# A change to a kernel

A Trainium2 kernel in raw Bass. Each change is traced through the code before it is run; then its result is given, and at the end why.

## The inputs

From the reference program:

~~~python
D_MODEL = 1024
BATCH = 1
SEQ = 512
DEPTH = 1
POOL_WINDOWS = (2, 4, 8, 16)
N_POOL_GROUPS = len(POOL_WINDOWS)
POOL_WIDTH = D_MODEL
POOL_GROUP = POOL_WIDTH // N_POOL_GROUPS
HEAD_DIM = 64
N_Q_HEADS = D_MODEL // HEAD_DIM
N_KV_HEADS = 2
GQA_GROUP = N_Q_HEADS // N_KV_HEADS
WINDOW = 128
BLOCK = 128
ROPE_DIM = HEAD_DIM // 4
ROPE_THETA = 500000.0
Q_WIDTH = N_Q_HEADS * HEAD_DIM
KV_WIDTH = N_KV_HEADS * HEAD_DIM
D_FF = 2816
CONV_WIDTH = 3
EPS = 1e-6
IN_WIDTH = POOL_WIDTH + Q_WIDTH + 2 * KV_WIDTH + 2 * D_MODEL
N_META = 16
GRID_W = 64
DN_HEADS = 4
DN_HEAD_DIM = 128
DN_WIDTH = DN_HEADS * DN_HEAD_DIM
DN_CHUNK = 64
CONV_W = 5
AT_Q_HEADS = 8
AT_KV_HEADS = 2
AT_HEAD_DIM = 64
AT_WIDTH = AT_Q_HEADS * AT_HEAD_DIM
AT_KV_WIDTH = AT_KV_HEADS * AT_HEAD_DIM
Q_BLOCK = 128
ROPE_THETA_2 = 10000.0
ROPE_AXIS_DIM = AT_HEAD_DIM // 2
D_FF_2 = 4 * D_MODEL
MIX_WIDTH = DN_WIDTH + AT_WIDTH
IN_COLS = 4 * DN_WIDTH + 4 * DN_HEADS + AT_WIDTH + 2 * AT_KV_WIDTH
def setup_inputs(seed=0):
    out = dict(first_inputs(seed))
    for name, value in second_inputs(seed + 1).items():
        if name != "x":
            out[name + "_2"] = value
    return out
def setup_inputs(seed=0):
    import zlib
    import numpy as np
    out = dict(_drawn_inputs(seed))
    spreads = {}
    factors = {'q_norm': 8.0,
     'k_norm': 8.0,
     'sinks': 53.69,
     'conv_b': 3.098,
     'dn_out_norm_2': 11.736,
     'q_norm_2': 24.29,
     'k_norm_2': 24.654,
     'norm_mix_pre_2': 2.869,
     'norm_mix_post_2': 4.116,
     'norm_mlp_pre_2': 15.132,
     'norm_mlp_post_2': 57.929}
    for name, (base, spread) in spreads.items():
        noise = np.random.default_rng([zlib.crc32(name.encode()), seed]).standard_normal(out[name].shape)
        drawn = base * np.exp(spread * noise) if base else spread * noise
        out[name] = __import__('jax').numpy.asarray(drawn.astype(out[name].dtype))
    for name, factor in factors.items():
        out[name] = (out[name] * factor).astype(out[name].dtype)
    return out
~~~

## The kernel

This version passes the check below. Parts that the changes do not touch are left out, as marked.

~~~python
from contextlib import ExitStack
import concourse.bass as bass
import numpy as np
from concourse import mybir
P = 128
F32 = mybir.dt.float32
F32R = mybir.dt.float32r
I32 = mybir.dt.int32
ALU = mybir.AluOpType
ACT = mybir.ActivationFunctionType
AX = mybir.AxisListType.X
T = 512
META = 16
L = META + T
HALF = L // 2
D = 1024
KT = D // P
EPS = 1e-6
FF = 2816
FT = FF // P
FF2 = 4 * D
FT2 = FF2 // P
NB = T // P
NLEV = 6
# ... lines 25 to 36 left out
U_DOWN2 = U_UP2 + FT2
N_UNITS = U_DOWN2 + FT2
assert N_UNITS % 4 == 0 and U_OUT2 % 4 == 0
# ... lines 40 to 53 stand in the diff
for _n, _w in _C:
    COFF[_n] = NCST
    NCST += _w
NC1 = P + 256 + 64 + 1
NC2 = 2 * L
def constants():
    eye = np.eye(P, dtype=np.float32)
    i = np.arange(P)
    c = np.zeros((P, NCST), np.float32)
    def put(name, a):
        c[:, COFF[name]:COFF[name] + a.shape[1]] = a
    put("ident", eye)
    put("blk64", (i[:, None] // 64 == i[None, :] // 64).astype(np.float32))
    put("swap", (i[:, None] == (i[None, :] + 64) % P).astype(np.float32))
    rot2 = np.zeros((P, P), np.float32)
# ... lines 69 to 73 left out
    put("rot2", rot2)
    put("upto_f", (i[:, None] <= i[None, :]).astype(np.float32))
    put("upto_b", (i[:, None] >= i[None, :]).astype(np.float32))
    lev = []
    for n in range(NLEV + 1):
        b = 1 << n
        row, col = i[:, None] // b, i[None, :] // b
        lev.append(((row % 2 == 1) & (col == row - 1)).astype(np.float32))
    put("lev_f", np.concatenate([m.T for m in lev], 1))
# ... lines 83 to 92 stand in the diff
            c1[m + 8, m] = -1.0
        elif m % 64 < 16:
            c1[m - 8, m] = 1.0
# ... lines 96 to 100 left out
    inv = np.float32(500000.0) ** (-np.arange(0, 16, 2, dtype=np.float32) / np.float32(16))
    c1[:, NC1 - 1] = np.where(i % 64 < 16, inv[i % 8], 0.0)
    t = np.arange(T)
    freqs = np.float32(10000.0) ** (-np.arange(16, dtype=np.float32) / np.float32(16))
    ang = np.zeros((P, L), np.float32)
    for m in range(P):
        x = (t // 64 if m % 64 < 32 else t % 64).astype(np.float32)
        ang[m, META:] = x * freqs[m % 16]
    return c, c1, np.concatenate([np.cos(ang), np.sin(ang)], 1).astype(np.float32)
def wait(eng, sem, value):
    if isinstance(value, int) and value <= 0:
        return
    eng.wait_ge(sem, value)
PE_M = ["A", "T", "P1", "XY1", "P2", "XY2", "P3", "XY3", "KV", "VN", "OS"]
DVE_M = ["D", "E", "X", "XY1", "XY2", "XY3", "KV", "O"]
ACT_M = ["E", "P1", "P2", "P3", "VN"]
PE_R = ["A", "T"] + [f"{s}{n}" for n in range(1, 7) for s in ("P", "XY")] + ["KV", "KS", "VN", "OS"]
DVE_R = ["D", "E", "X"] + [f"XY{n}" for n in range(1, 7)] + ["KV", "R", "O"]
ACT_R = ["E"] + [f"P{n}" for n in range(1, 7)] + ["VN"]
# ... lines 120 to 123 left out
pe_at, dve_at, act_at = _stage(PE_M, PE_R), _stage(DVE_M, DVE_R), _stage(ACT_M, ACT_R)
# ... lines 125 to 139 left out
    def settle(self):
        self.eng.wait_ge(self.sem, self.base + self.n)
def build(nc, w_stream, w_ba, x_t, vec, cst, cst1, cst2, pos, out):
    ctx = ExitStack()
    with ctx:
# ... lines 145 to 148 left out
        ps = ctx.enter_context(nc.psum_tensor("ps", [P, 8, 512], F32))
# ... lines 150 to 152 left out
        xT = sb("xT", [P, KT, L])
        h_hi = sb("h_hi", [P, KT, L], F32R)
# ... lines 155 to 157 left out
        C = sb("C", [P, NCST])
        V = sb("V", [P, NV])
        ones = sb("ones", [P, P])
        AC = 22080
        arena = sb("arena", [P, AC])
        def cst_ap(name, w=P, at=0):
            return C[:, COFF[name] + at:COFF[name] + at + w]
        def vcol(name, i=0):
            return V[:, VOFF[name] + i:VOFF[name] + i + 1]
# ... lines 167 to 190 left out
        rope_c, rope_s = ar(T), ar(T)
# ... lines 192 to 195 left out
        rs, rinv, t1, t2 = ar(2, T), ar(T), ar(T), ar(T)
        ang, nrd, ab = t1, t2, rinv
# ... lines 198 to 208 left out
        n_sq = nrm(2, L)
        n_h = nrm(2, L)
        n_rs = arena[:, AC - 5 * L:AC - 4 * L]
        n_ri = arena[:, AC - 6 * L:AC - 5 * L]
# ... lines 213 to 216 left out
        DQ, DK, DV = ar(4, L), ar(4, L), ar(4, L)
        DZ = ar(4, T)
        AQ = ar(4, T)
        OD = ar(4, T)
        G, BETA, BH, NBE, KD, EGL, GCC = (ar(5, 8) for _ in range(7))
# ... lines 222 to 229 left out
        s5 = OD[:, 0:2, :].rearrange("p a b -> p (a b)")[:, 0:L]
        pp = [ar(640), ar(640)]
        sq2, val2, root2 = [s5, pp[0][:, 0:L]], [e5, pp[1][:, 0:L]], [r5, i5]
        ppT = OD[:, 2:4, :].rearrange("p a b -> p (a b)")[:, 0:640].rearrange("p (a b) -> p a b", b=P)
# ... lines 234 to 239 stand in the diff
        rb = ar(4, T)
        F2 = arena[:, 0:8 * T].rearrange("p (a b) -> p a b", b=T)
        bat = x5[0:16, 1, 0:L]
        wba32 = n_sq.rearrange("p a b -> p (a b)")[:, 0:KT * 16].rearrange("p (a b) -> p a b", b=16)
# ... lines 244 to 247 left out
        names = ("z_tanh z_done att_hi att_ready ba_rows bat_ready pool_step act_step dve_step act_up dve_up tile_read qk_side qk_sqrt qk_dve kb_done kb_ready v_turned v_ready "
                 "rope_ready pads_ready win_ready pg_ready pm_read sq_ready sq_used rs_ready hn_ready hi_ready h_ready x_ready "
                 "s_ready s_read mx_ready exp_ready p_ready pT_ready pT_copied pv_done o_read gp_done "
                 "up_act up_read m1_ready silu_ready relu_ready ms_hi ms_ready m2_ready f2_ready "
                 "ba_split ba_done t2_read k2_act k2_side k2_sqrt k2_dve kb2_done kb2_ready v2_turned v2_ready "
                 "dn_act dn_dve dn_c c_act dn_sq dn_ss dn_sqrt dn_ready "
                 "s2_ready mx2_ready e2_ready p2_ready pT2_ready pT2_copied o2_done o2_read "
                 "ba_ready gc_done tab_ready on_sq on_ss on_rs mix_read "
                 "v_loaded c_loaded x_loaded misc_loaded c2_loaded ba_loaded ones_ready out_done fold_ready").split()
        S = {n: sem(n) for n in names}
        dn_pe = [sem(f"dn_pe{i}") for i in range(2)]
        dn_v = [sem(f"dn_v{i}") for i in range(2)]
        dn_a = [sem(f"dn_a{i}") for i in range(2)]
        dn_p = [sem(f"dn_p{i}") for i in range(2)]
        def rounds(u, i=0):
            return u // 4 + i + 1
        def parts_before(n):
            return 8 * n - (4 if n > 4 else 0)
# ... lines 266 to 273 left out
        def ds(i, n=1):
            return slice(i, i + n) if isinstance(i, int) else bass.ds(i, n)
        REAL = slice(META, L)
        halves = [slice(0, HALF), slice(HALF, L)]
# ... lines 278 to 286 stand in the diff
                        sp.wait_ge(split_done[j - 2], i + 1)
                    elif not isinstance(i, int) or i > 0:
                        sp.wait_ge(split_done[j + 2], i)
# ... lines 290 to 297 stand in the diff
            N_FIRST = -(-U_AT2 // 4)
            rep(sp, N_FIRST, load)
            sp.wait_ge(S["h_ready"], 32)
            sp.dma_start(arena[:, p4 + 2 * L + 640:p4 + 4 * L + 640], cst2).then_inc(S["c2_loaded"], 16)
            sp.dma_start(wba32, w_ba).then_inc(S["ba_loaded"], 16)
            with sp.Fori(N_FIRST, N_UNITS // 4, 1) as i:
                load(i)
            for f in range(KT):
                sp.wait_ge(S["x_ready"], 24 + f + 1)
                sp.dma_start(out[:, f, :], xT[:, f, REAL]).then_inc(S["out_done"], 16)
            sp.wait_ge(S["out_done"], 16 * KT)
        @block.gpsimd
        def _(pool):
            def split(i):
                for j in range(4):
                    pool.wait_ge(raw_ready[j % 2], 16 * (2 * i + j // 2 + 1))
                    if not isinstance(i, int) or i > 0:
                        pool.wait_ge(unit_done[j], i)
                    pool.nop(nofuse=True)
                    pool.wait_ge(S["ones_ready"], 1)
                    pool.tensor_scalar(w_hi[j][:], raw[j % 2][:], 1.0, 1.0, ALU.mult, ALU.mult).then_inc(S["pool_step"], 1)
                    pool.wait_ge(S["pool_step"], 4 * i + j + 1)
                    pool.tensor_tensor(w_lo[j][:], raw[j % 2][:], w_hi[j][:], ALU.subtract).then_inc(split_done[j], 1)
            n = U_OUT2 // 4 + 1
            rep(pool, n, split)
            if True:
                if True:
                    for st, d, name in in_order([], [f"EM{n}" for n in range(1, NLEV + 1)]):
# ... lines 326 to 328 left out
                        pool.wait_ge(dn_v[d], dve_at(st, "E"))
                        if lev > 1:
                            pool.wait_ge(dn_pe[d], pe_at(st, f"P{lev - 1}"))
                        pool.tensor_tensor(b["EM"], b["AT"], m.unsqueeze(1).to_broadcast([P, 4, P]), ALU.mult).then_inc(dn_p[d], 1)
            with pool.Fori(n, N_UNITS // 4, 1) as i:
                split(i)
        @block.scalar
        def _(act):
            step = Steps(act, S["act_step"])
            def a(o, i, f, **kw):
                return nc.scalar.activation(o, i, f, **kw)
            def square(n, f, src, cols):
                wait(act, S["sq_used"], 8 * n + f - 1)
                a(n_sq[:, f % 2, 0:cols], src, ACT.Square).then_inc(S["sq_ready"], 1)
            def inverse_root(src, tmp, dst, scale, bias, done):
                step(a(tmp, src, ACT.Ln, scale=scale, bias=bias))
                step.settle()
                a(dst, tmp, ACT.Exp, scale=-0.5).then_inc(done, 1)
            def log_set():
                act.preload_act_table_set("natural_log_exp_and_others")
            def root(n, src, w, load=True):
# ... lines 350 to 371 stand in the diff
            def qk_in(t, n, u, gain):
                product(act, u)
                wait(act, S["qk_side"], t - 1)
                wait(act, S["qk_dve"], t - 1)
                if t == 0:
                    act.wait_ge(S["rope_ready"], 4)
                a(sqb[:, t % 2, :], ps[:, n % 2, :], ACT.Square)
# ... lines 379 to 385 stand in the diff
            a(vT, ps[:, 1, :], ACT.Copy).then_inc(S["tile_read"], 1)
            qk_root(0)
            for t in range(1, 9):
                qk_in(t, 9 + t, U_Q + t - 1, vcol("q_norm"))
                if t == 1:
                    act.wait_ge(S["kb_done"], 1)
                    a(KB, ps[:, 6, :], ACT.Copy).then_inc(S["kb_ready"], 1)
                    act.wait_ge(S["v_turned"], 1)
                    a(vtok.rearrange("p a b -> p (a b)"), ps[:, 7, :], ACT.Copy).then_inc(S["v_ready"], 1)
# ... lines 395 to 397 left out
            def pooled_out(k):
                product(act, U_PM + k)
                for j in range(4):
                    a(U[:, 4 * k + j, REAL], ps[:, 2 + j, :], ACT.Copy, scale=vcol("pool_scale", 4 * k + j)).then_inc(S["pm_read"], 1)
            def gate(i):
# ... lines 403 to 407 left out
                if i < 8:
                    a(GA[:, i, :], ps[:, i % 2, :], ACT.Tanh, scale=0.5, bias=vcol("b_gate", 8 + i)).then_inc(S["tile_read"], 1)
                else:
                    wait(act, S["gp_done"], i - 9)
                    a(tg[:, i % 2, :], ps[:, i % 2, :], ACT.Tanh, scale=0.5, bias=vcol("b_gate", i - 8)).then_inc(S["tile_read"], 1)
# ... lines 413 to 423 left out
            def turned(n):
# ... lines 425 to 428 left out
                a(pT[:, 1, :], ps[:, 5, :], ACT.Copy).then_inc(S["pT_copied"], 1)
# ... lines 430 to 442 left out
            def up(i):
                for h in range(2):
                    j = 2 * i + h
                    for e, dst in ((0, cg), (1, cv)):
# ... lines 447 to 452 left out
                        a(dst[:, h, :], ps[:, q, :], ACT.Identity, scale=V[:, ds(j + VOFF["conv_w"] + 2 * 2 * FT + e * FT)],
                          bias=V[:, ds(j + VOFF["conv_b"] + e * FT)]).then_inc(S["up_act"], 1)
# ... lines 455 to 457 left out
            def m_high(src, n0, cnt):
                def body(i):
                    for j in range(4):
# ... lines 461 to 465 left out
                        a(g_hi[:, j, :], src[:, ds(k), :].rearrange("p a b -> p (a b)"), ACT.Copy).then_inc(S["ms_hi"], 1)
# ... lines 467 to 473 left out
            for j in range(2):
                act.wait_ge(unit_done[(us + j) % 4], ring_before(us, j, 5))
                a(g_hi[:, j, :], M1[:, 20 + j, :], ACT.Copy).then_inc(S["ms_hi"], 1)
# ... lines 477 to 480 left out
            high(3, slice(0, L))
            act.wait_ge(S["ba_loaded"], 16)
            act.wait_ge(S["ba_split"], 1)
            a(wba_hi[:, :, 0:16], wba32, ACT.Copy).then_inc(S["ba_split"], 1)
            def two(t, n=0):
                return ps[:, 2 * (t % 2):2 * (t % 2) + 2, 0:HALF]
            def flat(x):
                return x.rearrange("p (a b) -> p a b", a=2)
            def k2_in(t, n, u, gain):
# ... lines 490 to 494 left out
                a(flat(sq2[t % 2]), two(n), ACT.Square)
                a(flat(val2[t % 2]), two(n), ACT.Copy, scale=gain).then_inc(S["t2_read"], 1)
# ... lines 497 to 503 stand in the diff
            k2_root(0)
            k2_in(1, 2, U_AT2 + 2, vcol("q_norm2"))
            act.wait_ge(S["kb2_done"], 1)
            a(flat(AKB), ps[:, 4:6, 0:HALF], ACT.Copy).then_inc(S["kb2_ready"], 1)
            act.wait_ge(S["v2_turned"], 1)
            a(avtok[:, 0:4, :].rearrange("p a b -> p (a b)"), ps[:, 6, :], ACT.Copy)
            a(avtok[:, 4, :], ps[:, 7, 0:P], ACT.Copy).then_inc(S["v2_ready"], 1)
            for t in range(1, 4):
                k2_in(t + 1, t + 2, U_AT2 + 2 + t, vcol("q_norm2"))
                k2_root(t)
            act.wait_ge(S["ba_rows"], 1)
            wait(act, S["k2_dve"], 4)
            a(bat.rearrange("p (a b) -> p a b", a=2), ps[0:16, 0:2, 0:HALF], ACT.Copy).then_inc(S["bat_ready"], 1)
            k2_root(4)
# ... lines 518 to 523 stand in the diff
            a(NBE, tb[3], ACT.Ln).then_inc(S["tab_ready"], 1)
            gc = ps[:, 6, 0:40].rearrange("p (a b) -> p a b", b=8)
            gl = ps[:, 6, 40:80].rearrange("p (a b) -> p a b", b=8)
# ... lines 527 to 531 left out
            def exp2(n):
                act.wait_ge(S["mx2_ready"], n + 1)
                a(flat(pp[n % 2][:, 0:L]), ps[:, 4:6, 0:HALF], ACT.Exp, bias=small2[:, n % 2:n % 2 + 1],
                  accum_out=small2[:, 2 + n % 2:3 + n % 2]).then_inc(S["e2_ready"], 1)
            def turned2(n):
                act.wait_ge(S["pT2_ready"], n + 1)
                wait(act, S["o2_done"], n)
                a(ppT[:, 0:4, :].rearrange("p a b -> p (a b)"), ps[:, 6, :], ACT.Copy)
                a(ppT[:, 4, :], ps[:, 7, 0:P], ACT.Copy).then_inc(S["pT2_copied"], 1)
            def dn_copy(d):
                product(act, U_DN2 + d)
                if d >= 12:
                    a(DZ[:, d - 12, 0:HALF - META], two(d)[:, 0, META:HALF], ACT.Copy)
                    a(DZ[:, d - 12, HALF - META:T], two(d)[:, 1, :], ACT.Copy).then_inc(S["t2_read"], 1)
                    return
                wait(act, S["dn_c"], d - 1)
                a(flat(x5[:, d % 2, 2:L + 2]), two(d), ACT.Copy).then_inc(S["t2_read"], 1)
                wait(act, S["dn_c"], d)
                act.wait_ge(S["t2_read"], 6 + d + 1)
                a(y5, x5[:, d % 2, 2:L + 2], ACT.Copy, scale=vcol("dconv", 24 + d)).then_inc(S["c_act"], 1)
            def dn_tanh(d):
                wait(act, S["dn_c"], d)
                act.wait_ge(S["dn_dve"], d + 1)
                a(e5, y5, ACT.Tanh, scale=0.5).then_inc(S["c_act"], 1)
            def dn_root(d):
                act.wait_ge(S["dn_ss"], d + 1)
# ... lines 558 to 564 stand in the diff
                d = n // 2
                turned2(n)
                if n == 25:
                    log_set()
# ... lines 569 to 581 left out
            for f in range(4):
                a(h_hi[:, 4 + f, REAL], AQ[:, f, :], ACT.Copy).then_inc(S["att_hi"], 1)
            if True:
                if True:
                    for st, d, name in in_order(ACT_M, ACT_R, "a"):
# ... lines 587 to 589 left out
                        if name == "E" and d == 0 and st >= 0:
                            act.wait_ge(S["t2_read"], 22)
                            wait(act, S["z_done"], st)
                            a(tz, DZ[:, st, :], ACT.Tanh, scale=0.5).then_inc(S["z_tanh"], 1)
                        if name == "E":
                            act.wait_ge(dn_v[d], dve_at(st, "D"))
                            if st >= 0:
                                a(b["QE"], ps[:, L0, :].rearrange("p (a b) -> p a b", b=P), ACT.Exp)
                            a(b["EM"][r, :, 0:w], b["EM"][r, :, 0:w], ACT.Exp).then_inc(dn_a[d], 1)
                        elif name[0] == "P":
                            act.wait_ge(dn_pe[d], pe_at(st, name))
                            if st < 0:
                                a(b["P"][r, :, 0:w], ps[r, L0, 0:4 * w].rearrange("p (a b) -> p a b", b=w), ACT.Copy
                                  ).then_inc(dn_a[d], 1)
                            else:
                                a(pair_half(b["P"], int(name[1:]), d),
                                  pair_half(ps[:, L0, :].rearrange("p (a b) -> p a b", b=P), int(name[1:]), d), ACT.Copy
                                  ).then_inc(dn_a[d], 1)
                        elif name == "VN":
# ... lines 609 to 624 stand in the diff
                if f == 0:
                    act.wait_ge(S["h_ready"], parts_before(5))
                a(mixb[:, f, :], ps[:, f % 2, :], ACT.Copy)
                square(3, f, ps[:, f % 2, :], T)
            root(3, ps[:, 7, :], first, False)
            for f in range(KT):
                act.wait_ge(S["x_ready"], 16 + f + 1)
                square(4, f, xT[:, f, REAL], T)
            root(4, ps[:, 7, :], first, False)
            high(5, REAL)
            def up2(i):
                for q in range(4):
                    product(act, U_UP2 + q, i)
                    if isinstance(i, int):
# ... lines 639 to 647 left out
            for f in range(KT):
                a(F2[:, f, :], ps[:, f, :], ACT.Copy).then_inc(S["f2_ready"], 1)
# ... lines 650 to 652 left out
        def _(pe):
            mm = nc.tensor.matmul
# ... lines 655 to 667 left out
            def tile_pair(u, n, dst, pieces=(REAL,), order=range(KT), ready=None):
                for e in range(2):
                    pe.wait_ge(split_done[(u + e) % 4], rounds(u + e))
                for c, k in enumerate(order):
                    if ready:
                        pe.wait_ge(*ready(k))
                    else:
                        pe.wait_ge(S["h_ready"], parts_before(n) + k + 1)
# ... lines 676 to 688 left out
            ALL = [slice(0, T)]
            pe.wait_ge(S["ones_ready"], 1)
# ... lines 691 to 696 left out
            def qk_side(t):
                pe.wait_ge(S["tile_read"], (9 if t == 0 else t + 10))
                wait(pe, S["qk_sqrt"], t - 1)
                wait(pe, S["qk_dve"], t - 1)
                mm(ps[:, 2 + t % 2, :], cst_ap("blk64"), sqb[:, t % 2, :], start=True, stop=True)
                mm(ps[:, 4 + t % 2, :], rot1, qgb[:, t % 2, :], start=True, stop=True).then_inc(S["qk_side"], 1)
            pe.wait_ge(S["tile_read"], 7)
            tile(U_KV, 0, [ps[:, 0, :]])
            pe.wait_ge(S["tile_read"], 8)
            tile(U_KV + 1, 0, [ps[:, 1, :]])
            pe.wait_ge(S["misc_loaded"], 48)
            qk_side(0)
            for t in range(1, 9):
                pe.wait_ge(S["tile_read"], t + 8)
                tile(U_Q + t - 1, 0, [ps[:, (9 + t) % 2, :]])
                if t == 1:
                    pe.wait_ge(S["qk_dve"], 1)
                    mm(ps[:, 6, :], cst_ap("swap"), KA, start=True, stop=True).then_inc(S["kb_done"], 1)
                    pe.wait_ge(S["rs_ready"], 1)
                    pe.wait_ge(S["tile_read"], 10)
                    for b in range(NB):
                        last = nc.tensor.transpose(ps[:, 7, b * P:(b + 1) * P], vT[:, b * P:(b + 1) * P], cst_ap("ident"))
# ... lines 719 to 828 left out
            pe.wait_ge(S["rs_ready"], 3)
# ... lines 830 to 834 left out
            def k2_side(t):
                pe.wait_ge(S["t2_read"], 1 if t == 0 else t + 2)
                wait(pe, S["k2_sqrt"], t)
# ... lines 838 to 850 left out
            pe.wait_ge(S["k2_sqrt"], 1)
# ... lines 852 to 903 left out
            def dn_sum(d):
                pe.wait_ge(S["dn_sq"], d + 1)
                pe.wait_ge(S["t2_read"], 6 + 12 + d // 2 + 1)
                if d % 2:
                    pe.wait_ge(S["dn_sqrt"], d)
# ... lines 909 to 911 left out
            def wide_half(d, part):
                u = U_DN2 + d
                if part == 0:
                    wait(pe, S["t2_read"], 6 + d - 1)
                    if d >= 14:
                        pe.wait_ge(S["dn_sqrt"], 2 * (d - 13))
                    pe.wait_ge(split_done[u % 4], rounds(u))
                for k in range(4 * part, 4 * part + 4):
                    for n, (w, h) in enumerate(((w_hi, h_hi), (w_hi, h_lo), (w_lo, h_hi))):
                        for c in range(2):
                            last = mm(two(d)[c], w[u % 4][:, k, :], h[:, k, halves[c]], start=(k == 0 and n == 0),
                                      stop=(k == KT - 1 and n == 2))
                if part == 1:
                    last.then_inc(unit_done[u % 4], 1)
            wide_half(0, 0)
# ... lines 927 to 938 stand in the diff
            pe.wait_ge(S["tab_ready"], 3)
            for n in range(32):
                d = n // 2
# ... lines 942 to 952 left out
            if True:
                if True:
                    for st, d, name in in_order(PE_M, PE_R):
# ... lines 956 to 967 left out
                        if name == "A":
                            wait(pe, dn_v[d], dve_at(st - 1, "O") if st > 0 else (dve_at(-1, "O") if st == 0 else 0))
# ... lines 970 to 976 left out
                        elif name == "T":
                            pe.wait_ge(dn_v[d], dve_at(st, "E"))
# ... lines 979 to 982 left out
                                    last = nc.tensor.transpose(hd(L2, h), b["X"][:, h, :], cst_ap("ident"))
                        elif name[0] == "P":
                            n = int(name[1:])
                            pe.wait_ge(dn_v[d], dve_at(st, "X" if n == 1 else f"XY{n - 1}"))
                            if not meta:
                                pe.wait_ge(dn_p[d], NLEV * st + n)
# ... lines 989 to 999 left out
                        elif name == "KV":
                            pe.wait_ge(dn_v[d], dve_at(st, "XY3" if meta else "XY6"))
# ... lines 1002 to 1005 left out
                        elif name == "KS":
                            for h in range(4):
                                last = mm(L1[:, h * P:(h + 1) * P], DK[:, h, cols], ST[d][:, h, :], start=True, stop=True)
                        elif name == "VN":
                            pe.wait_ge(dn_v[d], dve_at(st, "KV" if meta else "R"))
                            R = b["X"] if meta else b["P"]
                            for h in range(4):
                                last = mm(L2[r, h * P:(h + 1) * P], b["Y"][r, h, r], R[r, h, :], start=True, stop=True)
                        elif name == "OS":
                            pe.wait_ge(dn_a[d], act_at(st, "VN"))
                            for h in range(4):
                                hc = slice(h * P, (h + 1) * P)
                                if not meta:
                                    mm(L3[:, hc], ST[d][:, h, :], b["QE"][:, h, :], start=True, stop=False)
                                    mm(L3[:, hc], b["EM"][:, h, :], b["QD"][:, h, :], start=False, stop=True)
                                last = mm(L0[:, hc], b["AT"][r, h, :], b["EM"][r, h, :], start=True, stop=True)
# ... lines 1022 to 1028 stand in the diff
                if f > 1:
                    wait(pe, S["sq_ready"], 24 + f - 1)
                    tile(U_OUT2 + f, 0, [ps[:, f % 2, :]])
# ... lines 1032 to 1034 left out
            pe.wait_ge(S["rs_ready"], 4)
            for f in range(KT):
                squares(4, f, [ps[:, 7, :]], ALL)
            def up2(i):
                for q in range(4):
                    if isinstance(i, int) and q < 2:
# ... lines 1041 to 1056 left out
        def _(dve):
            v = nc.vector
            step = Steps(dve, S["dve_step"])
            def parts(n, cols, normal, count=KT):
                w = cols.stop - cols.start
                def low(f):
                    dve.wait_ge(S["hi_ready"], parts_before(n) + f + 1)
                    v.tensor_tensor(h_lo[:, f, cols], n_h[:, f % 2, 0:w], h_hi[:, f, cols], ALU.subtract).then_inc(S["h_ready"], 1)
                for f in range(count):
                    if f >= 2:
                        dve.wait_ge(S["h_ready"], parts_before(n) + f - 1)
                    normal(f, n_h[:, f % 2, 0:w])
                    if f:
                        low(f - 1)
                low(count - 1)
            def gained(name, cols):
                w = cols.stop - cols.start
                def normal(f, dst):
                    v.scalar_tensor_tensor(out=dst, in0=xT[:, f, cols], scalar=vcol(name, f), in1=n_ri[:, 0:w],
                                           op0=ALU.mult, op1=ALU.mult).then_inc(S["hn_ready"], 1)
                return normal
            v.memset(ones[:], 1.0).then_inc(S["ones_ready"], 1)
            v.memset(U[:, :, 0:META], 0.0)
            dve.wait_ge(S["v_loaded"], 16)
            for name, n, c in (("q_norm", 1, 0.125), ("q_norm2", 1, 0.125), ("b_gate", 16, 0.5), ("pool_scale", 8, 0.5),
                               ("dn_norm", 1, 0.5)):
                x = V[:, VOFF[name]:VOFF[name] + n]
                step(v.tensor_scalar(x, x, c, None, ALU.mult))
            dve.wait_ge(S["misc_loaded"], 48)
            step(v.tensor_copy(posf, posi))
            step.settle()
            step(v.tensor_scalar(ang, posf, invf, None, ALU.mult))
            step.settle()
            big = 12582912.0
            step(v.tensor_scalar(ab, ang, 1.0 / (2 * np.pi), None, ALU.mult))
            step.settle()
            step(v.tensor_scalar(ab, ab, big, None, ALU.add))
            step.settle()
            step(v.tensor_scalar(ab, ab, big, None, ALU.subtract))
            step.settle()
            src = ang
            for c, dst in ((6.28125, nrd), (0.0019340515136718750, ang), (1.2556659146e-06, nrd)):
                step(v.scalar_tensor_tensor(out=dst, in0=ab, scalar=-c, in1=src, op0=ALU.mult, op1=ALU.add))
                step.settle()
                src = dst
            v.tensor_scalar(nrd, nrd, 3.1415925, -3.1415925, ALU.min, ALU.max).then_inc(S["rope_ready"], 1)
            dve.wait_ge(S["rope_ready"], 1)
            step(v.tensor_scalar(ang, nrd, -1.0, None, ALU.mult))
            step.settle()
            v.tensor_tensor(ab, nrd, ang, ALU.max).then_inc(S["rope_ready"], 1)
            dve.wait_ge(S["rs_ready"], 1)
            parts(0, REAL, gained("attn_norm", REAL))
            def windows(g):
                u2 = U[:, 2 * g:2 * g + 2, :]
                dve.wait_ge(S["tile_read"], 2 * g + 2)
                wait(dve, S["win_ready"], g)
                src, d = u2, 1
                for n in range(g + 1):
                    dst = (W0, W1)[n % 2]
                    lo = 2 * d - 1
                    step(v.tensor_tensor(dst[:, :, lo:L], src[:, :, lo:L], src[:, :, lo - d:L - d], ALU.add))
                    step.settle()
                    src, d = dst, 2 * d
                other = W1 if src is W0 else W0
                cnt = cnt16[:, 16 * g:16 * g + 16].unsqueeze(1).to_broadcast([P, 2, 16])
                step(v.tensor_tensor(other[:, :, 0:16], src[:, :, META:META + 16], cnt, ALU.mult))
                step.settle()
                step(v.tensor_tensor(u2[:, :, META:META + 16], other[:, :, 0:16], u2[:, :, META:META + 16], ALU.subtract))
                v.scalar_tensor_tensor(out=u2[:, :, META + 16:L], in0=src[:, :, META + 16:L], scalar=1.0 / d,
                                       in1=u2[:, :, META + 16:L], op0=ALU.mult, op1=ALU.subtract).then_inc(S["win_ready"], 1)
# ... lines 1127 to 1135 left out
            def qk(t):
                out_ = KA if t == 0 else Q[:, t - 1, :]
                dve.wait_ge(S["qk_sqrt"], t + 1)
                if t == 0:
                    dve.wait_ge(S["rope_ready"], 4)
# ... lines 1141 to 1146 left out
                v.tensor_tensor(out_, t1, rs[:, t % 2, :], ALU.mult).then_inc(S["qk_dve"], 1)
# ... lines 1148 to 1217 left out
            def mixed(f, dst):
# ... lines 1219 to 1224 left out
                v.scalar_tensor_tensor(out=dst, in0=GA[:, f, :], scalar=0.5, in1=U[:, f, REAL], op0=ALU.mult, op1=ALU.add
                                       ).then_inc(S["hn_ready"], 1)
            parts(1, REAL, mixed)
            for f in range(KT):
                product(dve, U_OUT + f)
                v.tensor_tensor(xT[:, f, REAL], xT[:, f, REAL], ps[:, f % 2, :], ALU.add).then_inc(S["x_ready"], 1)
            dve.wait_ge(S["rs_ready"], 2)
            parts(2, REAL, gained("ffn_norm", REAL))
            def up(i):
                for h in range(2):
                    j = 2 * i + h
                    for e, dst in ((0, cg), (1, cv)):
# ... lines 1237 to 1239 left out
                        v.scalar_tensor_tensor(out=dst[:, h, 1:T], in0=ps[:, q, 0:T - 1], scalar=V[:, ds(j + (w + 2 * FT))],
                                               in1=dst[:, h, 1:T], op0=ALU.mult, op1=ALU.add).then_inc(S["dve_up"], 1)
                        dve.wait_ge(S["dve_up"], 4 * i + q + 1)
                        v.scalar_tensor_tensor(out=dst[:, h, 2:T], in0=ps[:, q, 0:T - 2], scalar=V[:, ds(j + w)],
                                               in1=dst[:, h, 2:T], op0=ALU.mult, op1=ALU.add).then_inc(S["up_read"], 1)
# ... lines 1245 to 1263 left out
            for f in range(KT):
                v.tensor_tensor(xT[:, f, REAL], xT[:, f, REAL], ps[:, f, :], ALU.add).then_inc(S["x_ready"], 1)
            dve.wait_ge(S["rs_ready"], 3)
# ... lines 1267 to 1274 left out
            dve.wait_ge(S["c2_loaded"], 16)
            for t in range(5):
                dve.wait_ge(S["k2_sqrt"], t + 1)
# ... lines 1278 to 1287 left out
                else:
                    v.tensor_tensor(AQ[:, t - 1, :], y5[:, REAL], root2[t % 2][:, REAL], ALU.mult).then_inc(S["k2_dve"], 1)
# ... lines 1290 to 1364 left out
            def conv_norm(d):
                dst = (DQ if d < 4 else DK)[:, d % 4, :]
                dve.wait_ge(S["dn_sqrt"], d + 1)
                v.tensor_tensor(dst, dst, (r5, i5)[d % 2], ALU.mult).then_inc(S["dn_ready"], 1)
# ... lines 1369 to 1390 left out
            for f in range(4):
                dve.wait_ge(S["att_hi"], f + 1)
                v.tensor_tensor(h_lo[:, 4 + f, REAL], AQ[:, f, :], h_hi[:, 4 + f, REAL], ALU.subtract).then_inc(S["att_ready"], 1)
            if True:
                if True:
                    for st, d, name in in_order(DVE_M, DVE_R, "v"):
# ... lines 1397 to 1407 left out
                        EM, X, Y, AT = (b[n][r, :, r] for n in ("EM", "X", "Y", "AT"))
# ... lines 1409 to 1415 left out
                        if name == "X" and d == 0 and not meta:
                            dve.wait_ge(S["z_tanh"], st + 1)
                            v.scalar_tensor_tensor(out=DZ[:, st, :], in0=tz, scalar=1.0, in1=DZ[:, st, :], op0=ALU.add,
                                                   op1=ALU.mult).then_inc(S["z_done"], 1)
# ... lines 1420 to 1462 left out
                        elif name == "KV":
                            dve.wait_ge(dn_pe[d], pe_at(st, "KV"))
                            if not meta:
                                dve.wait_ge(dn_p[d], NLEV * (st + 1))
                            step(v.tensor_tensor(b["AT"][r], L0[r], col(KD, P), ALU.mult))
                            last = v.tensor_tensor(b["X"][r], L3[r], col(BH, P), ALU.mult)
                        elif name == "R":
                            dve.wait_ge(dn_pe[d], pe_at(st, "KS"))
                            dve.wait_ge(dn_v[d], dve_at(st, "KV"))
                            step(v.tensor_tensor(b["P"], L1, col(NBE, P), ALU.mult))
                            step.settle()
                            last = v.tensor_tensor(b["P"], b["P"], b["X"], ALU.add)
                        elif name == "O":
# ... lines 1476 to 1478 left out
                            else:
                                o = OD[:, :, blk * P:(blk + 1) * P]
# ... lines 1481 to 1483 left out
                                    step(v.tensor_tensor(o, o, L3, ALU.add))
                                egl = EGL[:, blk, 4 * d:4 * d + 4].unsqueeze(2).to_broadcast([P, 4, P])
                                step(v.tensor_tensor(ST[d], ST[d], egl, ALU.mult))
# ... lines 1487 to 1501 stand in the diff
                step(v.scalar_tensor_tensor(out=src[:, f, :], in0=src[:, f, :], scalar=vcol(name, f), in1=n_ri[:, 0:T],
                                            op0=ALU.mult, op1=ALU.mult))
                step.settle()
                v.tensor_tensor(xT[:, f, REAL], xT[:, f, REAL], src[:, f, :], ALU.add).then_inc(S["x_ready"], 1)
            dve.wait_ge(S["rs_ready"], 4)
            for f in range(KT):
                add_normed(mixb, "mix_post", f)
            dve.wait_ge(S["rs_ready"], 5)
            parts(5, REAL, gained("mlp_pre", REAL))
# ... lines 1511 to 1518 left out
            dve.wait_ge(S["rs_ready"], 6)
# ... lines 1520 to 1526 left out
def kernel(**inputs):
    import concourse.bacc as _bacc
    from concourse.bass_utils import run_bass_kernel_spmd as _run
    I = {k: np.asarray(v) for k, v in inputs.items()}
# ... lines 1531 to 1535 left out
    stream = np.concatenate([
        t_in[0:8], t_in[16:18], t_in[8:16], pool, t_in[26:34], t_in[18:26], _tiles(I["w_out"][0]), t_up,
        I["w_down"][0].reshape(FT, P, D), t_at[4:6], t_at[0:4], _tiles(w_in2[:, 0:2048]), _tiles(I["w_out_2"][0]),
        _tiles(I["w_up_2"][0]), I["w_down_2"][0].reshape(FT2, P, D)])
    w_ba = np.ascontiguousarray(w_in2[:, 2048:2064].reshape(KT, P, 16).transpose(1, 0, 2).reshape(P, KT * 16))
    x = np.concatenate([I["meta_tokens_2"], I["x"][0]])
    x_t = np.ascontiguousarray(x.T.reshape(KT, P, L).transpose(1, 0, 2))
    def rows(v):
        return np.broadcast_to(np.asarray(v).reshape(1, -1), (P, np.asarray(v).size))
    def twice(v):
        return np.concatenate([v[0], v[0]]).reshape(P, 1)
    sinks = I["sinks"][0].reshape(2, 4, 2).transpose(0, 2, 1)
    vec = np.ascontiguousarray(np.concatenate([
        _cols(I["attn_norm"]), _cols(I["b_gate"]), _cols(I["pool_scale"]), twice(I["q_norm"]), twice(I["k_norm"]),
# ... lines 1550 to 1556 stand in the diff
              "pos": pos}
    nc = _bacc.Bacc("TRN2", target_bir_lowering=False, num_devices=1)
    args = [nc.dram_tensor(f"in_{n}", a.shape, mybir.dt.from_np(a.dtype), kind="ExternalInput").ap() for n, a in arrays.items()]
# ... lines 1560 to 1562 left out
    return r.results[0]["out_0"].transpose(2, 1, 0).reshape(1, T, D)
~~~

## The check

Each version is built for the chip and then run in the instruction-level simulator with its race detector on. The run must end, and the outputs must be finite and agree with the reference within bounds. A version can fail by a data race, a semaphore race, a deadlock, NaN or inf, wrong values, a read of memory that it has not written, or a refusal by the build. The simulator fills memory that was never written with NaN and refuses most reads of bytes that still belong to an earlier tile. The race detector takes semaphore waits and drains, with what follows from them, as order. Queue order serves between TensorE's matmuls and transposes, except in the row-tile case below; on another engine it does not order a compute instruction's write after an earlier compute instruction's read, whatever the distance. It also counts as data races, when nothing orders them, two engines on one PSUM bank and 32-partition quadrant, reads included; two matmuls from different row tiles of one tiling mode into one bank and quadrant; and two Pool instructions in which different Q7 cores both read or both write the same 16 partitions, the cores being counted from each operand's start partition. A wait on an engine's compute instruction covers its earlier compute instructions. Most reads of SBUF or PSUM bytes last written under another tensor's name are refused, padding included.

## Change 1, to the kernel above

~~~diff
--- before.py
+++ after.py
@@ -40,14 +40,14 @@
 _V = [("attn_norm", 8), ("b_gate", 16), ("pool_scale", 8), ("q_norm", 1), ("k_norm", 1), ("sinks", 16),
       ("ffn_norm", 8), ("conv_w", 3 * 2 * FT), ("conv_b", 2 * FT), ("mix_pre", 8), ("mix_post", 8),
       ("mlp_pre", 8), ("mlp_post", 8), ("dconv", 5 * 12), ("a_log", 8), ("dt_bias", 8), ("dn_norm", 1),
-      ("q_norm2", 1), ("k_norm2", 1)]
+      ("q_norm2", 1), ("k_norm2", 1), ("half_pi", 1), ("eps", 1), ("eps4", 1), ("eps512", 1)]
 VOFF = {}
 NV = 0
 for _n, _w in _V:
     VOFF[_n] = NV
     NV += _w
 _C = [("ident", P), ("blk64", P), ("rot2", P), ("swap", P), ("upto_f", P), ("upto_b", P),
-      ("lev_f", (NLEV + 1) * P), ("lev_b", (NLEV + 1) * P), ("half_pi", 1), ("eps", 1), ("eps4", 1), ("eps512", 1),
+      ("lev_f", (NLEV + 1) * P), ("lev_b", (NLEV + 1) * P),
       ("rows_f", NLEV + 1), ("rows_b", NLEV + 1)]
 COFF = {}
 NCST = 0
@@ -83,10 +83,6 @@
     put("lev_b", np.concatenate(lev, 1))
     put("rows_f", np.stack([-((i >> n) % 2 == 0).astype(np.float32) for n in range(NLEV + 1)], 1))
     put("rows_b", np.stack([-((i >> n) % 2 == 1).astype(np.float32) for n in range(NLEV + 1)], 1))
-    put("half_pi", np.full((P, 1), np.pi / 2, np.float32))
-    put("eps", np.full((P, 1), EPS, np.float32))
-    put("eps4", np.full((P, 1), 4 * EPS, np.float32))
-    put("eps512", np.full((P, 1), 512 * EPS, np.float32))
     c1 = np.zeros((P, NC1), np.float32)
     for m in range(P):
         if m % 64 < 8:
@@ -234,6 +230,7 @@
         ar.at = p4
         lane = [{n: ar(4, P) for n in ("EM", "QE", "QD", "AT", "X", "Y", "P")} for _ in range(2)]
         ST = [ar(4, P) for _ in range(2)]
+        head_sq = [lane[0][n].rearrange("p a b -> p (a b)") for n in ("EM", "X", "Y", "P")]
         tz = arena[:, ar.at:ar.at + T]
         ar = Area()
         M2 = ar(FT2, T)
@@ -278,9 +275,7 @@
         block = ctx.enter_context(nc.Block())
         @block.sync
         def _(sp):
-            for k in range(0, KT, 4):
-                sp.dma_start(xT[:, k:k + 4, :], x_t[:, k:k + 4, :]).then_inc(S["x_loaded"], 16)
-            sp.dma_start(V[:], vec).then_inc(S["v_loaded"], 16)
+            sp.dma_start(xT[:, 0:4, :], x_t[:, 0:4, :]).then_inc(S["x_loaded"], 16)
             def load(i):
                 for j in range(4):
                     if j >= 2:
@@ -290,8 +285,13 @@
                     sp.dma_start(raw[j % 2][:].rearrange("p a b -> p (a b)"),
                                  w_stream[ds(4 * i + j), :, :].rearrange("a p n -> p (a n)")
                                  ).then_inc(raw_ready[j % 2], 16)
+                    if isinstance(i, int) and i == 0:
+                        if j == 0:
+                            sp.dma_start(xT[:, 4:8, :], x_t[:, 4:8, :]).then_inc(S["x_loaded"], 16)
+                            sp.dma_start(V[:], vec).then_inc(S["v_loaded"], 16)
+                        if j == 1:
+                            sp.dma_start(C[:], cst).then_inc(S["c_loaded"], 16)
                 if isinstance(i, int) and i == 0:
-                    sp.dma_start(C[:], cst).then_inc(S["c_loaded"], 16)
                     sp.dma_start(rot1, cst1[:, 0:P]).then_inc(S["misc_loaded"], 16)
                     sp.dma_start(band[:], cst1[:, P:]).then_inc(S["misc_loaded"], 16)
                     sp.dma_start(posi, pos).then_inc(S["misc_loaded"], 16)
@@ -350,22 +350,22 @@
                 if load:
                     log_set()
                 act.wait_ge(S["sq_used"], 8 * (n + 1))
-                inverse_root(src, w(n_rs), w(n_ri), 1.0 / D, cst_ap("eps", 1), S["rs_ready"])
+                inverse_root(src, w(n_rs), w(n_ri), 1.0 / D, vcol("eps"), S["rs_ready"])
             def first(x):
                 return x[:, 0:T]
             def high(n, cols):
                 for f in range(KT):
                     act.wait_ge(S["hn_ready"], parts_before(n) + f + 1)
                     a(h_hi[:, f, cols], n_h[:, f % 2, 0:cols.stop - cols.start], ACT.Copy).then_inc(S["hi_ready"], 1)
-            act.wait_ge(S["c_loaded"], 16)
-            act.wait_ge(S["x_loaded"], 32)
             for f in range(KT):
+                act.wait_ge(S["x_loaded"], 16 if f < 4 else 32)
                 square(0, f, xT[:, f, REAL], T)
+            act.wait_ge(S["v_loaded"], 16)
             root(0, ps[:, 7, :], first)
             high(0, REAL)
             act.wait_ge(S["rope_ready"], 2)
             a(rope_s, nrd, ACT.Sin).then_inc(S["rope_ready"], 1)
-            a(rope_c, ab, ACT.Sin, scale=-1.0, bias=cst_ap("half_pi", 1)).then_inc(S["rope_ready"], 1)
+            a(rope_c, ab, ACT.Sin, scale=-1.0, bias=vcol("half_pi")).then_inc(S["rope_ready"], 1)
             for f in range(8):
                 product(act, U_POOLIN + f)
                 a(U[:, f, REAL], ps[:, f % 2, :], ACT.Copy).then_inc(S["tile_read"], 1)
@@ -379,7 +379,7 @@
                 a(qgb[:, t % 2, :], ps[:, n % 2, :], ACT.Copy, scale=gain).then_inc(S["tile_read"], 1)
             def qk_root(t):
                 act.wait_ge(S["qk_side"], t + 1)
-                inverse_root(ps[:, 2 + t % 2, :], rs[:, t % 2, :], rs[:, t % 2, :], 1.0 / 64, cst_ap("eps", 1), S["qk_sqrt"])
+                inverse_root(ps[:, 2 + t % 2, :], rs[:, t % 2, :], rs[:, t % 2, :], 1.0 / 64, vcol("eps"), S["qk_sqrt"])
             log_set()
             qk_in(0, 8, U_KV, vcol("k_norm"))
             product(act, U_KV + 1)
@@ -497,7 +497,7 @@
             def k2_root(t):
                 act.wait_ge(S["k2_side"], t + 1)
                 r = flat(root2[t % 2])
-                inverse_root(ps[:, 4:6, 0:HALF], r, r, 1.0 / 64, cst_ap("eps", 1), S["k2_sqrt"])
+                inverse_root(ps[:, 4:6, 0:HALF], r, r, 1.0 / 64, vcol("eps"), S["k2_sqrt"])
             k2_in(0, 0, U_AT2, vcol("k_norm2"))
             product(act, U_AT2 + 1)
             a(flat(x5[:, 1, 0:L]), two(1), ACT.Copy).then_inc(S["t2_read"], 1)
@@ -518,6 +518,7 @@
             act.wait_ge(S["ba_done"], 1)
             act.wait_ge(S["ba_ready"], 1)
             a(tb[0], ps[:, 7, 0:80].rearrange("p (a b) -> p a b", b=16)[:, :, 0:8], ACT.Tanh, scale=0.5)
+            log_set()
             a(tb[2], tb[2], ACT.Exp, scale=-1.0)
             a(small2[:, 8:16], V[:, VOFF["a_log"]:VOFF["a_log"] + 8], ACT.Exp).then_inc(S["tab_ready"], 1)
             act.wait_ge(S["ba_ready"], 2)
@@ -558,7 +559,7 @@
                 wait(act, S["dn_ready"], d - 1)
                 q = d < 4
                 inverse_root(two(12 + d // 2), flat((r5, i5)[d % 2]), flat((r5, i5)[d % 2]), float(P) if q else 1.0,
-                             cst_ap("eps512" if q else "eps4", 1), S["dn_sqrt"])
+                             vcol("eps512" if q else "eps4"), S["dn_sqrt"])
             exp2(0)
             exp2(1)
             for n in range(32):
@@ -609,16 +610,19 @@
                             act.wait_ge(dn_pe[d], pe_at(st, name))
                             a(b["EM"][r, :, :], ps[r, L2, :].rearrange("p (a b) -> p a b", b=P), ACT.Copy).then_inc(dn_a[d], 1)
             log_set()
+            act.wait_ge(dn_v[0], dve_at(NB - 1, "O"))
+            act.wait_ge(dn_v[1], dve_at(NB - 1, "O"))
             for h in range(4):
-                act.wait_ge(dn_v[0], dve_at(NB - 1, "O"))
-                act.wait_ge(dn_v[1], dve_at(NB - 1, "O"))
-                wait(act, S["on_ss"], h - 1)
-                a(n_sq[:, h % 2, 0:T], OD[:, h, :], ACT.Square).then_inc(S["on_sq"], 1)
+                a(head_sq[h], OD[:, h, :], ACT.Square).then_inc(S["on_sq"], 1)
+            def head_high(h):
+                act.wait_ge(S["hn_ready"], parts_before(4) + h + 1)
+                a(h_hi[:, h, REAL], n_h[:, h % 2, 0:T], ACT.Copy).then_inc(S["hi_ready"], 1)
+            for h in range(4):
                 act.wait_ge(S["on_ss"], h + 1)
-                wait(act, S["hn_ready"], 32 + h)
-                inverse_root(ps[:, 2 + h, :], n_rs[:, 0:T], n_ri[:, 0:T], 1.0 / P, cst_ap("eps", 1), S["on_rs"])
-                act.wait_ge(S["hn_ready"], 32 + h + 1)
-                a(h_hi[:, h, REAL], n_h[:, h % 2, 0:T], ACT.Copy).then_inc(S["hi_ready"], 1)
+                inverse_root(ps[:, 2 + h, :], head_sq[h], head_sq[h], 1.0 / P, vcol("eps"), S["on_rs"])
+                if h:
+                    head_high(h - 1)
+            head_high(3)
             mixb = F2
             for f in range(KT):
                 product(act, U_OUT2 + f)
@@ -927,12 +931,13 @@
             scores2(0)
             wide_half(0, 1)
             pe.wait_ge(S["ba_ready"], 3)
-            for b in range(5):
-                r = slice(0, P if b < 4 else META)
-                for d in range(2):
-                    mm(ps[:, 6, 8 * b + 4 * d:8 * b + 4 * d + 4], cst_ap("upto_b" if d and b < 4 else "upto_f")[r, :],
-                       G[r, b, 4 * d:4 * d + 4], start=True, stop=True)
-                last = mm(ps[:, 6, 40 + 8 * b:48 + 8 * b], ones[r, :], G[r, b, :], start=True, stop=True)
+            sums = ps[:, 6, 0:40].rearrange("p (a b) -> p a b", b=8)
+            for d in range(2):
+                h4 = slice(4 * d, 4 * d + 4)
+                mm(sums[:, 0:4, h4], cst_ap("upto_b" if d else "upto_f"), G[:, 0:4, h4], start=True, stop=True)
+            mm(ps[:, 6, 40:72], ones[:], G[:, 0:4, :], start=True, stop=True)
+            mm(sums[:, 4, :], cst_ap("upto_f")[0:META, :], G[0:META, 4, :], start=True, stop=True)
+            last = mm(ps[:, 6, 72:80], ones[0:META, :], G[0:META, 4, :], start=True, stop=True)
             last.then_inc(S["gc_done"], 1)
             scores2(1)
             pe.wait_ge(S["ba_ready"], 4)
@@ -1022,7 +1027,7 @@
                         last.then_inc(dn_pe[d], 1)
             for h in range(4):
                 pe.wait_ge(S["on_sq"], h + 1)
-                mm(ps[:, 2 + h, :], ones[:], n_sq[:, h % 2, 0:T], start=True, stop=True).then_inc(S["on_ss"], 1)
+                mm(ps[:, 2 + h, :], ones[:], head_sq[h], start=True, stop=True).then_inc(S["on_ss"], 1)
             tile_pair(U_OUT2, 4, [[ps[:, 0, :]], [ps[:, 1, :]]], order=(4, 5, 6, 7, 0, 1, 2, 3),
                       ready=lambda k: (S["att_ready"], k - 3) if k >= 4 else (S["h_ready"], parts_before(4) + k + 1))
             for f in range(1, KT):
@@ -1487,15 +1492,14 @@
                                 step.settle()
                                 last = v.tensor_tensor(ST[d], ST[d], L0, ALU.add)
                         last.then_inc(dn_v[d], 1)
+            dve.wait_ge(S["z_done"], 4)
+            for f in range(4):
+                step(v.scalar_tensor_tensor(out=DZ[:, f, :], in0=OD[:, f, :], scalar=vcol("dn_norm"), in1=DZ[:, f, :],
+                                            op0=ALU.mult, op1=ALU.mult))
+            step.settle()
             def heads(f, dst):
-                if True:
-                    dve.wait_ge(S["on_rs"], f + 1)
-                    wait(dve, S["hn_ready"], 32 + f)
-                    step(v.scalar_tensor_tensor(out=OD[:, f, :], in0=OD[:, f, :], scalar=vcol("dn_norm"), in1=n_ri[:, 0:T],
-                                                op0=ALU.mult, op1=ALU.mult))
-                    step.settle()
-                    dve.wait_ge(S["z_done"], 4)
-                    v.tensor_tensor(dst, OD[:, f, :], DZ[:, f, :], ALU.mult).then_inc(S["hn_ready"], 1)
+                dve.wait_ge(S["on_rs"], f + 1)
+                v.tensor_tensor(dst, DZ[:, f, :], head_sq[f], ALU.mult).then_inc(S["hn_ready"], 1)
             parts(4, REAL, heads, 4)
             mixb = F2
             def add_normed(src, name, f):
@@ -1550,7 +1554,7 @@
         rows(sinks), _cols(I["ffn_norm"]), _cols(I["conv_w"]), _cols(I["conv_b"]), _cols(I["norm_mix_pre_2"]),
         _cols(I["norm_mix_post_2"]), _cols(I["norm_mlp_pre_2"]), _cols(I["norm_mlp_post_2"]), _cols(I["conv_w_2"]),
         rows(I["a_log_2"]), rows(I["dt_bias_2"]), I["dn_out_norm_2"].reshape(P, 1), twice(I["q_norm_2"]),
-        twice(I["k_norm_2"])], 1))
+        twice(I["k_norm_2"]), *(np.full((P, 1), c, np.float32) for c in (np.pi / 2, EPS, 4 * EPS, 512 * EPS))], 1))
     cst, cst1, cst2 = constants()
     pos = np.ascontiguousarray(np.broadcast_to(I["positions"].reshape(1, T), (P, T)))
     arrays = {"w_stream": stream, "w_ba": w_ba.reshape(P, KT, 16), "x_t": x_t, "vec": vec, "cst": cst, "cst1": cst1, "cst2": cst2,
~~~

### Trace

1. The hunks, in order.
- `_V`/`_C`: `half_pi, eps, eps4, eps512` move from tensor `C` to four columns at the end of `V`.
- `constants()`: the four `put` calls go.
- `head_sq`: four [P,512] views of lane 0 `EM, X, Y, P` in `arena`.
- SP prologue: x halves, `V` and `C` are issued at new places; semaphores `x_loaded`, `v_loaded`, `c_loaded`.
- ACT start: the `c_loaded` wait goes, `x_loaded` is waited at 16 or 32, and `v_loaded` 16 is added before `root`.
- ACT biases now use `vcol(...)`.
- One `log_set()` is added before `tb[2]` Exp.
- ACT head norm: squares and roots in `head_sq`; `on_sq`, `on_ss`, `on_rs`, `hn_ready`, `hi_ready`.
- PE: gate sums in bank 6 become five matmuls; the head sums read `head_sq`.
- DVE: `DZ` is premultiplied by `OD`; `heads` becomes one product.
- Host: `vec` gains four columns.

2. Constants. `vec` ends with `twice(k_norm_2)` and then pi/2, EPS, 4*EPS, 512*EPS, the order of `_V`. The DVE loop that scales `V` in place touches q_norm, q_norm2, b_gate, pool_scale and dn_norm, so none of the new columns. ACT's first use, in `root(0, ...)`, comes after `act.wait_ge(S["v_loaded"], 16)`; one DMA increments that semaphore, so 16 is its full count. The values and their order close.

3. SP prologue by hand. The first DMA is `xT[:, 0:4, :]`, `x_loaded` +16. `load(0)`, j=0: `if j >= 2` is false, and the branch for later trips needs `i > 0`, so nothing is waited on. SP issues raw[0], then `xT[:, 4:8, :]`, also `x_loaded` +16, then `V`. Then j=1: raw[1], then `C`. At j=2 SP waits on `split_done[0]` >= 1, after both x DMAs have been issued. Both x DMAs can be in flight together on one semaphore.

4. ACT on that semaphore: `act.wait_ge(S["x_loaded"], 16 if f < 4 else 32)`. For f=0 the value 16 is wanted while up to 32 increments are in flight. Can 16 be met without the first half having landed? The Trainium skill's DMA page says that the 16 increments come one per SDMA engine (or early from the sequencer when fewer are used), that the engines finish independently, and that two DMAs in flight sharing a semaphore let the later one's early completions fill the count of the earlier. Example: 12 engines finish both transfers' shares far enough to give 12 + 4 = 16, with four shares of `xT[:, 0:4]` still moving. `square(0, 0, xT[:, 0, REAL], T)` then reads them. Does issue order on one queue help? The same page denies that completion is FIFO per issuing engine. The raw[0] DMA between them is not waited on either. The code before waited only for 32, the total of both. So this is a wait that different increments can meet, on the first ACT instruction. The 32 wait for f=4..7 is the full total and is sound.

5. The removed `act.wait_ge(S["c_loaded"], 16)`. `C` is read by PE in `qk_side(0)`: `mm(ps[:, 2 + t % 2, :], cst_ap("blk64"), ...)`. Before, PE got there through `tile_read` from ACT, which had waited for `C`. Now the printed waits just before it are `tile_read` and `misc_loaded` 48; the latter counts rot1, band and posi, not `C`. No printed line waits on `c_loaded` any more; PE lines 691 to 696 are left out and could hold one.

6. Gate sums. Block b<4, direction d is written at `sums[:, b, 4d:4d+4]`, the same column 8b+4d as before, with `upto_f` for d=0 and `upto_b` for d=1. Block 4 uses `upto_f` on 16 rows for both directions, as the old `d and b < 4` did. Totals go to 40..71 and 72..79. Every matmul is its own group with `start=True` and disjoint columns, so clearing bits loses no partial sum. `ps[:, 6, 40:72]` is [P,32] against a [P,4,8] moving operand: equal in count, 32, different in rank; whether the builder objects is not shown. Values close.

7. `head_sq` lifetime. ACT waits for `dve_at(NB - 1, "O")` on both lanes before writing the lane 0 tiles. `KV` on DVE waits for Pool through `dn_p`, and ACT's `VN` write of `EM` precedes PE's `OS`. The DVE lines at the start of O are left out. PE reads `head_sq[h]` after `on_sq` h+1. ACT overwrites it with Ln only after `on_ss` h+1; Exp in place follows `step.settle()`. DVE reads after `on_rs` h+1. Closed by those waits. The added 4 columns of `V` are 16 bytes per partition; `head_sq` adds none.

8. Handshake of the head norm. `parts_before(4)` = 32. ACT: root 0, root 1, high 0 (needs `hn_ready` 33), root 2, high 1 (34), root 3, high 2 (35), high 3 (36). DVE: normal 0 needs `on_rs` 1; normal 1 needs `on_rs` 2; low 0 needs `hi_ready` 33; normal 2 needs `h_ready` 33 and `on_rs` 3; normal 3 needs `h_ready` 34 and `on_rs` 4; low 3 needs `hi_ready` 36. Each need is produced earlier in the other engine's list or in DVE's own, so no cycle. The two `n_h` slots are freed by `low(f-2)`.

9. DVE premultiply. `DZ` needs `z_done` 4, waited on. Has `OD` landed for DVE itself? Its add is a `step`, and the printed `step.settle()` before `last = v.tensor_tensor(ST[d], ST[d], L0, ALU.add)` waits for it. The later `heads` read of `DZ` follows `step.settle()`. ACT only reads `OD` meanwhile and DVE no longer writes it. The product OD*dn_norm*DZ*root equals the former one.

10. `log_set()` before Exp only selects a set that has exp and ln; Tanh stands before it. No buffer is touched. It closes.

11. Weighing. The head norm, gate sums and constants hold. One ordering gap remains. The `x_loaded` 16 wait is met first, at the start of the run, and its increments come from two unordered DMAs on every schedule. The forecast is a failure as a semaphore race on `x_loaded`.

Verdict before the run: it fails with a semaphore race (chance of passing: 13 in 100).

### Result

The version failed with a semaphore race.

~~~text
SemaphoreRace: Activation (I-442) waits for semaphore $196 x_loaded >= 16, which can be met by SP (I-52) (incremented it to 16) and also by SP (I-54) (incremented it to 32): on hardware the wait may pass after either.
~~~

## Trying a fix

Step 4 found it: Activation (I-442) is the wait for `x_loaded` >= 16, and SP's (I-52) and (I-54) are the two `xT` halves sharing $196. Each half needs its own semaphore. The `c_loaded` wait missing in step 5 is restored too, after the first root.

~~~diff
--- before.py
+++ after.py
@@ -251,5 +251,5 @@
                  "s2_ready mx2_ready e2_ready p2_ready pT2_ready pT2_copied o2_done o2_read "
                  "ba_ready gc_done tab_ready on_sq on_ss on_rs mix_read "
-                 "v_loaded c_loaded x_loaded misc_loaded c2_loaded ba_loaded ones_ready out_done fold_ready").split()
+                 "v_loaded c_loaded x_loaded x2_loaded misc_loaded c2_loaded ba_loaded ones_ready out_done fold_ready").split()
         S = {n: sem(n) for n in names}
         dn_pe = [sem(f"dn_pe{i}") for i in range(2)]
@@ -288,5 +288,5 @@
                     if isinstance(i, int) and i == 0:
                         if j == 0:
-                            sp.dma_start(xT[:, 4:8, :], x_t[:, 4:8, :]).then_inc(S["x_loaded"], 16)
+                            sp.dma_start(xT[:, 4:8, :], x_t[:, 4:8, :]).then_inc(S["x2_loaded"], 16)
                             sp.dma_start(V[:], vec).then_inc(S["v_loaded"], 16)
                         if j == 1:
@@ -359,8 +359,9 @@
                     a(h_hi[:, f, cols], n_h[:, f % 2, 0:cols.stop - cols.start], ACT.Copy).then_inc(S["hi_ready"], 1)
             for f in range(KT):
-                act.wait_ge(S["x_loaded"], 16 if f < 4 else 32)
+                act.wait_ge(S["x_loaded" if f < 4 else "x2_loaded"], 16)
                 square(0, f, xT[:, f, REAL], T)
             act.wait_ge(S["v_loaded"], 16)
             root(0, ps[:, 7, :], first)
+            act.wait_ge(S["c_loaded"], 16)
             high(0, REAL)
             act.wait_ge(S["rope_ready"], 2)
~~~

Each half of `xT` now has one DMA and one full count of 16, so no other increment can meet either wait. The `c_loaded` wait reaches PE through `hi_ready` and `h_ready`, and SP issues `C` before its first blocking wait, so no cycle arises. One more semaphore is needed. A left-out wait for `x_loaded` at 32 would now deadlock, and the head norm was never reached before. Both seem unlikely. Chance of passing: 83 in 100.

The patched version passed the check.

The pass bears out separate semaphores for the halves of `xT`; the patched version was not run on a chip. That part cures the fault and keeps the early squares. "Each half needs its own semaphore" is stricter than the rule: on the printed lines, a wait for 32 before the first square, as before the change, would also be sound, but would take the early squares back. No run tested the `c_loaded` wait alone; on the printed lines it holds ACT earlier than `qk_side(0)` needs, giving up overlap of `C` with `high(0, REAL)`. That the head norm "was never reached before" is not shown by the message. The forecast guessed about left-out waits.

## Why change 1 failed

The Trainium skill's DMA page advises one semaphore per in-flight slot, because engines finish independently. Between DMAs sharing a semaphore, an increment left out of a wait's count is safe only if ordered after that wait or after the increments counted; the second transfer's were ordered after neither. Before the change the wait for 32, the total, protected these reads. A chip could be harmed too: that page reports stale partitions seen on trn2 from this pattern (this kernel on a chip: not run).

The trace in hindsight. The forecast of a failure was right, by the true cause. Step 4 decided it. Step 7 rested partly on left-out DVE lines of O. As the patched version leaves those parts as they were, its pass settles for the checker the [P,32] against [P,4,8] doubt of step 6, the `head_sq` lifetimes of step 7 and the handshake of step 8.

To carry over. When a change splits one wait for the total of several in-flight DMAs into partial waits, check that the increments each partial wait leaves out are ordered after that wait or after the increments it counts; otherwise add that order, or give each transfer its own semaphore. When it drops a wait, look for other engines that relied on it indirectly.
